# A change to a kernel

A Trainium2 kernel in Tile. Each change is traced through the code before it is run; then its result is given, and at the end why.

## The inputs

From the reference program:

~~~python
D_MODEL = 1024
BATCH = 1
SEQ = 256
DEPTH = 2
CHUNK = 64
N_META = 16
D_CONV = 512
CONV_WIDTH = 31
N_HEADS = 8
Q_LORA = 256
KV_LORA = 128
NOPE_DIM = 64
ROPE_DIM = 32
QK_DIM = NOPE_DIM + ROPE_DIM
V_DIM = 64
ROPE_THETA = 10000.0
Q_BLOCK = 128
N_IN = 2 * D_CONV + Q_LORA + KV_LORA + ROPE_DIM + 2 * D_MODEL
PEER_HEADS = 8
PEER_QDIM = 256
PEER_HALF = PEER_QDIM // 2
N_KEYS = 128
N_EXPERTS = N_KEYS * N_KEYS
PEER_TOPK = 16
PEER_BLOCK = 256
EPS = 1e-6
MASK_VALUE = -1e30
PAD_CHUNK = 2 ** 30
kernel_name = 'hybrid_conv_mla_peer_trunk'
_drawn_inputs = setup_inputs
def setup_inputs(seed: int = 0) -> dict:
    key = jax.random.key(seed)
    ks = jax.random.split(key, 24)
    f32 = jnp.float32
    def w(k, shape, fan_in):
        return jax.random.normal(k, shape, f32) * (fan_in ** -0.5)
    def gain(k, shape):
        return 1.0 + 0.02 * jax.random.normal(k, shape, f32)
    def bias(k, shape):
        return 0.02 * jax.random.normal(k, shape, f32)
    return {
        'x': jax.random.normal(ks[0], (BATCH, SEQ, D_MODEL), f32),
        'meta_tokens': jax.random.normal(ks[1], (N_META, D_MODEL), f32),
        'mix_norm_g': gain(ks[2], (DEPTH, D_MODEL)),
        'w_in': w(ks[3], (DEPTH, D_MODEL, N_IN), D_MODEL),
        'conv_w': w(ks[4], (DEPTH, CONV_WIDTH, D_CONV), CONV_WIDTH),
        'conv_b': bias(ks[5], (DEPTH, D_CONV)),
        'conv_ln_g': gain(ks[6], (DEPTH, D_CONV)),
        'conv_ln_b': bias(ks[7], (DEPTH, D_CONV)),
        'w_conv_out': w(ks[8], (DEPTH, D_CONV, D_MODEL), D_CONV),
        'q_a_norm_g': gain(ks[9], (DEPTH, Q_LORA)),
        'w_uq': w(ks[10], (DEPTH, Q_LORA, N_HEADS * QK_DIM), Q_LORA),
        'kv_a_norm_g': gain(ks[11], (DEPTH, KV_LORA)),
        'w_ukv': w(ks[12], (DEPTH, KV_LORA, N_HEADS * (NOPE_DIM + V_DIM)), KV_LORA),
        'q_norm_g': gain(ks[13], (DEPTH, QK_DIM)),
        'k_norm_g': gain(ks[14], (DEPTH, QK_DIM)),
        'w_mla_out': w(ks[15], (DEPTH, N_HEADS * V_DIM, D_MODEL), N_HEADS * V_DIM),
        'w_out': w(ks[16], (DEPTH, D_MODEL, D_MODEL), D_MODEL),
        'ffn_norm_g': gain(ks[17], (DEPTH, D_MODEL)),
        'peer_wq': w(ks[18], (DEPTH, D_MODEL, PEER_HEADS * PEER_QDIM), D_MODEL),
        'peer_keys': w(ks[19], (DEPTH, PEER_HEADS, 2, N_KEYS, PEER_HALF), PEER_HALF),
        'peer_u': w(ks[20], (DEPTH, N_EXPERTS, D_MODEL), D_MODEL),
        'peer_v': w(ks[21], (DEPTH, N_EXPERTS, D_MODEL), D_MODEL),
    }
def setup_inputs(seed=0):
    import zlib
    import numpy as np
    out = dict(_drawn_inputs(seed))
    spreads = {}
    factors = {'mix_norm_g': 5.042,
     'conv_b': 3.018,
     'conv_ln_g': 5.179,
     'conv_ln_b': 6.083,
     'q_a_norm_g': 8.0,
     'kv_a_norm_g': 8.0,
     'q_norm_g': 8.0,
     'k_norm_g': 8.0,
     'ffn_norm_g': 8.0,
     'peer_wq': 2.835,
     'peer_keys': 2.827,
     'peer_u': 3.112,
     'peer_v': 2.811}
    for name, (base, spread) in spreads.items():
        noise = np.random.default_rng([zlib.crc32(name.encode()), seed]).standard_normal(out[name].shape)
        drawn = base * np.exp(spread * noise) if base else spread * noise
        out[name] = jnp.asarray(drawn.astype(out[name].dtype))
    for name, factor in factors.items():
        out[name] = (out[name] * factor).astype(out[name].dtype)
    return out
~~~

## The kernel

This version passes the check below. Parts that the changes do not touch are left out, as marked.

~~~python
from contextlib import ExitStack
import concourse.bass as bass
import concourse.tile as tile
from concourse import mybir
from concourse._compat import with_exitstack
F32 = mybir.dt.float32
F32R = mybir.dt.float32r
F16 = mybir.dt.float16
I32 = mybir.dt.int32
U32 = mybir.dt.uint32
AF = mybir.ActivationFunctionType
OP = mybir.AluOpType
AX = mybir.AxisListType
PSUM = bass.MemoryType.PSUM
D = 1024
NL = 2
META = 16
T = 272
NH = 8
KW = 31
EPS = 1e-6
NEG = -3.0e38
WS = 16384.0
TAPS = [6, 6, 7, 8] + [9] * 12
KD = 21
# ... lines 26 to 42 stand in the diff
RW = (0.585, 0.51)
C_MIX, C_FFN, C_CW, C_CB, C_LG, C_LB, C_QA, C_KVA, C_QN, C_KN = 0, 8, 16, 140, 144, 148, 152, 154, 155, 156
N_COLS = 157
QT = ((16, 128), (144, 128), (0, 16))
@with_exitstack
def trunk_kernel(ctx: ExitStack, tc: tile.TileContext, a: dict, out: bass.AP, dbg=None, stop=None):
    nc = tc.nc
    V, S, G, PE = nc.vector, nc.scalar, nc.gpsimd, nc.tensor
    ctx.enter_context(tc.manual_schedule())
    pp = ctx.enter_context(tc.tile_pool(name="persist", bufs=1))
    def mm(o, l, r, start, stop):
        PE.matmul(o, l, r, start=start, stop=stop, skip_group_check=True)
    srcs = []
    for l in range(NL):
        srcs += [a["w_in"][l, i] for i in range(14)]
        srcs += [a["w_mla"][l, i] for i in range(2)]
# ... lines 59 to 66 left out
    state = {"dma": 0, "use": 0}
# ... lines 68 to 70 left out
    def dma_to(n):
        while state["dma"] < min(n, len(ring)):
            k = ring[state["dma"]]
            v = k - n_l * NL + 64
            if v in (4, 9):
                r = state["pool"].tile([128, 2, 1024], F32, name="wr5")
            elif v >= 14 and v % 3 == 2:
                r = state["old"](v % 2).rearrange("p (a b) -> p a b", a=2)
            else:
                r = pp.tile([128, 2, 1024], F32, name="wraw", bufs=RAW)
# ... lines 81 to 85 left out
            state["dma"] += 1
    def peek_w(n):
        k = state["use"] + n
        return raws[k // 2][:, k % 2]
    def next_w():
        k = state["use"]
        state["use"] += 1
        if k % 2 == 0:
            if k // 2 in ring:
                dma_to(ring.index(k // 2) + RAW)
            state["w"] = raws[k // 2][:, 0]
            return state["w"]
        state["w"] = raws.pop(k // 2)[:, 1]
        return state["w"]
    hT = pp.tile([128, 8, T], F32, name="hT")
    cols = [pp.tile([128, N_COLS], F32, name=f"cols{l}") for l in range(NL)]
    S.dma_start(cols[0], a["cols"][0])
    dma_to(1)
    for c, n in ((0, 1), (1, 1), (2, 2), (4, 2), (6, 2)):
        nc.sync.dma_start(hT[:, c:c + n], a["hT"][:, c:c + n])
        nc.sync.dma_start(first[0][:, :, c * 128:(c + n) * 128], srcs[0][:, :, c * 128:(c + n) * 128])
    dma_to(RAW)
    warm = pp.tile([128, 1], F32, name="warm")
# ... lines 109 to 113 left out
    ident = pp.tile([128, 128], F32, name="ident")
    V.tensor_scalar(ident, di, 0.0, None, op0=OP.is_equal)
    cs_.close()
    io = pp.tile([128, 128], F32, name="io")
    G.iota(io, pattern=[[1, 128]], base=0, channel_multiplier=0, allow_small_or_imprecise_dtypes=True)
    ioh = pp.tile([128, 128, 2], F16, name="ioh")
    V.tensor_copy(ioh, io[:, :, None].to_broadcast([128, 128, 2]))
    io16 = pp.tile([128, 16, 16], F16, name="io16")
    V.tensor_copy(io16, io[:, 0:16, None].to_broadcast([128, 16, 16]))
    ones = pp.tile([128, 128], F32, name="ones")
    V.memset(ones, 1.0)
    strip = pp.tile([128, 31], F32, name="strip")
    V.memset(strip, 0.0)
    V.memset(strip[:, 15:16], 1.0)
    kone = pp.tile([128, 128], F32, name="kone")
    V.memset(kone, 0.0)
    V.memset(kone.rearrange("p (g x) -> p g x", g=4)[:, :, 8:10], 1.0)
    strip2 = pp.tile([128, 32], F32, name="strip2")
    V.memset(strip2, 0.0)
    V.memset(strip2[0:64, 15:16], 1.0)
    V.memset(strip2[64:128, 16:17], 1.0)
    ec = pp.tile([128, 2], F32, name="ec")
    V.memset(ec[:, 0:1], 0.0)
    V.memset(ec[:, 1:2], EPS)
    for g in range(4):
# ... lines 139 to 145 stand in the diff
    wlo = pp.tile([128, 256], F32, name="wlo")
    def rsqrt(pool, x, shape, y):
        run_all(rsqrt_steps(pool, x, shape, y))
        return y
    def run_all(g):
        for _ in g:
            pass
    RK = 64.0 / 9
    def rsqrt_steps(pool, x, shape, y):
        w = pool.tile([128, T], F32, name="rq_w")
        n = 1
        for s_ in shape[1:]:
            n *= s_
        w = w[:, :n]
        if len(shape) == 3:
            w = w.rearrange("p (a b) -> p a b", a=shape[1])
        V.tensor_scalar(y.bitcast(I32), x.bitcast(I32), -0.5, float(0x5f3759df), op0=OP.mult, op1=OP.add)
        V.tensor_tensor(w, y, y, op=OP.mult)
        V.tensor_tensor(w, w, x, op=OP.mult)
        yield
        V.scalar_tensor_tensor(w, w, -10.0 / 3, w, op0=OP.add, op1=OP.mult)
        V.scalar_tensor_tensor(y, w, 5.0, y, op0=OP.add, op1=OP.mult)
        yield
        V.scalar_tensor_tensor(w, y, -4.5 / 64, y, op0=OP.mult, op1=OP.mult)
        V.tensor_tensor(w, w, x, op=OP.mult)
        V.scalar_tensor_tensor(y, w, 1.5, y, op0=OP.add, op1=OP.mult)
        yield
    def dump(name, ap):
        if dbg is not None and name in dbg:
            nc.sync.dma_start(dbg[name], ap)
    def scaled(xg, l, c, base, c0):
        S.activation(xg[:, c, c0:], hT[:, c, c0:], AF.Copy, scale=cols[l][:, base + c:base + c + 1])
    def square(sq, c, c0):
        S.activation(sq[:, c, c0:], hT[:, c, c0:], AF.Square)
# ... lines 180 to 182 left out
    for l in range(NL):
        last = l == NL - 1
        t0 = META if last else 0
        TQ = T - t0
        qtiles = QT[:2] if last else QT
# ... lines 188 to 200 left out
            def tile(shape, dt, name, **kw):
                return (tw if name in ("sq", "kh", "g0", "g1") else mpa if name in MIXQ else mpb).tile(shape, dt, name=name, **kw)
        zs = ExitStack()
        zp = zs.enter_context(tc.tile_pool(name=f"z{l}", bufs=1, space=PSUM))
# ... lines 205 to 217 left out
        xg, sq = big("xg", [8, T]), big("sq", [8, T])
# ... lines 219 to 222 left out
        qh, kh = pp.tile([128, 8, T], F32, name="xh"), mp.tile([128, 8, T], F32, name="kh")
# ... lines 224 to 227 left out
        for c in range(8):
            if carry:
                V.tensor_add(hT[:, c, carry[2]:], hT[:, c, carry[2]:], carry[0][c])
# ... lines 231 to 233 left out
        for g in range(4):
            g_ = slice(32 * g, 32 * g + 2)
            V.tensor_copy(seln[g_], ident[g_, 32 * g:32 * g + 2, None].to_broadcast([2, 2, 128]))
# ... lines 237 to 241 left out
        else:
            p = zp.tile([128, 512], F32, name="z", bufs=3)
            for _ in range(11):
                mm(p[:, 0:128], ones, ones, True, True)
# ... lines 246 to 256 left out
        def ztile(c0, x=None):
            x = xg if x is None else x
            n = T - c0
            w_ = next_w()
            p = zp.tile([128, 512], F32, name="z", bufs=3)
            for c in range(8):
                mm(p[:, :n], w_[:, c * 128:(c + 1) * 128], x[:, c, c0:], c == 0, c == 7)
            return p[:, :n]
        def ztile2():
            ws = [next_w(), next_w()]
            ps = [zp.tile([128, 512], F32, name="z", bufs=3) for _ in range(2)]
            for c in range(8):
                for w_, p in zip(ws, ps):
                    mm(p[:, :T], w_[:, c * 128:(c + 1) * 128], xg[:, c], c == 0, c == 7)
            return [p[:, :T] for p in ps]
        def sums(dst, src, n):
            for c in range(n):
                mm(dst, ones, src[:, c], c == 0, c == n - 1)
# ... lines 275 to 292 left out
        def attention():
# ... lines 294 to 307 left out
            def qhead(h):
                pq = aps()
                for c in range(2):
                    mm(pq[:, :TQ], wuq[c][:, h * 128:(h + 1) * 128], cq[:, c, t0:], c == 0, c == 1)
# ... lines 312 to 321 left out
            def qsum(h):
                g = 32 * (h % 4)
                mm(st[g:g + 16, t0:], strip[0:96, 15 - h // 4:31 - h // 4], sks[h][0:96, :TQ], False, False)
            def ksum(p):
                mm(st[32 * p:32 * p + 16], strip2[:, 7:23], kps[p], False, p == 3)
# ... lines 327 to 330 left out
            mm(st, kone[64:96], sqr[64:96], True, False)
# ... lines 332 to 352 left out
            for p in range(4):
                pk = aps()
                mm(pk[:, :T], wuk[:, p * 128:(p + 1) * 128], cq[:, 2], True, True)
# ... lines 356 to 364 left out
            S.activation(kh[64:96], kr[64:96, None, :].to_broadcast([32, 8, T]), AF.Copy)
            for i, (q0, n) in enumerate(QT):
                pv = aps()
                mm(pv[:n], cq[:, 2, q0:q0 + n], wuv, True, True)
# ... lines 369 to 377 left out
            for i, (q0, n) in enumerate(QT):
                PE.transpose(pt[:n, i * 128:(i + 1) * 128], ss[:, q0:q0 + n], ident)
# ... lines 380 to 398 left out
            for i, (q0, n) in enumerate(QT):
                PE.transpose(pk[:, q0:q0 + n], rw[:n, i], ident[:n, :n])
# ... lines 401 to 404 left out
            for b in range(2):
                pbs = [aps() for _ in range(4)]
                for g in range(4):
                    g_ = slice(32 * g, 32 * g + 2)
                    mm(pbs[g][:, :T], seln[g_, b], rk[g_], True, True)
# ... lines 410 to 418 left out
            def score(p):
                b = [aps(), aps()]
                pss = [[b[e][:, 0:144] for e in range(2)], [b[e][:, 144:144 + T] for e in range(2)]]
                for e in range(2):
                    for i, (q0, n) in enumerate(QT[:2]):
                        mm(pss[i][e], qh[0:98, 2 * p + e, q0:q0 + n], kh[0:98, 2 * p + e, 0:q0 + n], True, True)
                return pss
            def softmax(p, pss):
# ... lines 427 to 430 left out
                for e in range(2):
                    for i in range(2):
                        V.tensor_reduce(mx[:, 2 * i + e:2 * i + e + 1], pss[i][e], axis=AX.X, op=OP.max)
# ... lines 434 to 448 left out
            def turn(p):
                pr, _ = PR.pop(p)
                p1, p2, p3 = aps(), aps(), aps()
                for e in range(2):
                    PE.transpose(p1[:, e * 256:e * 256 + 128], pr[0][:, e, 16:144], ident)
                    PE.transpose(p1[:, e * 256 + 128:e * 256 + 256], pr[1][:, e, 16:144], ident)
                for e in range(2):
                    PE.transpose(p2[:, e * 128:e * 128 + 128], pr[1][:, e, 144:272], ident)
                for e in range(2):
                    PE.transpose(p3[0:16, e * 256:e * 256 + 128], pr[0][:, e, 0:16], ident)
                    PE.transpose(p3[0:16, e * 256 + 128:e * 256 + 256], pr[1][:, e, 0:16], ident)
# ... lines 460 to 468 left out
            def mix(p):
                t1, t2, t3 = TP.pop(p)
                po = aps()
                def o_(e):
                    return po[e * 64:e * 64 + 64, 16:272]
                def hs(e):
                    return slice((2 * p + e) * 64, (2 * p + e) * 64 + 64)
                for e in range(2):
                    mm(o_(e), vt[0][:, hs(e)], t1[:, e], True, False)
                for e in range(2):
                    mm(o_(e)[:, 128:256], vt[1][:, hs(e)], t2[:, e], False, False)
                for e in range(2):
                    mm(o_(e), vt[2][0:16, hs(e)], t3[:, e], False, True)
                return po
            def out_(p, po):
                S.activation(oo[:, 0, p, 16:], po[:, 16:272], AF.Copy)
                rests.append((p, po))
            def rest():
                while rests:
                    p, po = rests.pop()
                    V.tensor_tensor(oo[:, 1, p, 16:], po[:, 16:272], oo[:, 0, p, 16:].bitcast(F32), op=OP.subtract)
            def meta_score():
                pm = aps()
                pmv = pm[0:16, 0:128].rearrange("p (h k) -> p h k", h=8)
                for h in range(NH):
                    mm(pmv[:, h], qh[0:98, h, 0:16], kh[0:98, h, 0:16], True, True)
                return pmv
            def meta_softmax(pmv):
                sm_ = mp.tile([16, 8, 16], F32, name="sm_")
                V.tensor_tensor(sm_, pmv, sc[0:16, 2, :, None].to_broadcast([16, 8, 16]), op=OP.mult)
                mxm = mp.tile([16, 8], F32, name="mxm")
                V.tensor_reduce(mxm, sm_, axis=AX.X, op=OP.max)
                V.tensor_tensor(sm_, sm_, mxm[:, :, None].to_broadcast([16, 8, 16]), op=OP.subtract)
                S.activation(sm_, sm_, AF.Exp)
                V.tensor_reduce(mxm, sm_, axis=AX.X, op=OP.add)
                V.reciprocal(mxm, mxm)
                V.tensor_tensor(sm_, sm_, mxm[:, :, None].to_broadcast([16, 8, 16]), op=OP.mult)
                return sm_
            def meta_turn(sm_):
                pt = aps()
                for h in range(NH):
                    PE.transpose(pt[0:16, h * 16:h * 16 + 16], sm_[:, h], ident[0:16, 0:16])
# ... lines 511 to 513 left out
            def meta_mix(tm):
                po = aps()
                for h in range(NH):
                    mm(po[(h % 2) * 64:(h % 2) * 64 + 64, (h // 2) * 16:(h // 2) * 16 + 16],
                       vt[2][0:16, h * 64:h * 64 + 64], tm[:, h], True, True)
                pov = po[:, 0:64].rearrange("p (c t) -> p c t", c=4)
                S.activation(oo[:, 0, :, 0:16], pov, AF.Copy)
                return pov
            def meta_rest(pov):
                V.tensor_tensor(oo[:, 1, :, 0:16], pov, oo[:, 0, :, 0:16].bitcast(F32), op=OP.subtract)
            for x in range(11):
                p = x // 2
                if x % 2 == 0:
                    if p < 4:
                        ps = score(p)
                    if p >= 2:
                        po = mix(p - 2)
                    yield
                    if p >= 2:
                        out_(p - 2, po)
# ... lines 534 to 538 left out
                else:
# ... lines 540 to 542 left out
                    if not last:
# ... lines 544 to 554 left out
                    if not last and x == 1:
# ... lines 556 to 558 left out
            if not last:
# ... lines 560 to 566 left out
        def conv(n, cs=(0, 1, 2, 3)):
            for _ in range(n):
# ... lines 569 to 579 left out
        def conv2():
# ... lines 581 to 587 left out
            for _ in range(2):
# ... lines 589 to 598 left out
        def high(i, n):
            w_ = peek_w(n)
# ... lines 601 to 609 left out
            elif x in (0, 1):
                if not xhs_:
                    xhs_.append(pp.tile([128, 8 * T], F32, name="xh"))
# ... lines 613 to 617 left out
            parts[i] = hi.bitcast(F32R), lo.bitcast(F32R), w_
            S.activation(parts[i][0], w_, AF.Copy)
            if i in (21, 23, 25, 27):
                S.activation(parts[i][1], w_, AF.Copy, scale=-1.0)
        def low(i):
            hi, lo, w_ = parts[i]
            if i in (21, 23, 25, 27):
                G.dma_start(lo, w_, accum_op=OP.add)
            else:
                (G if i in (20, 22, 24, 26) else V).tensor_tensor(lo, w_, hi.bitcast(F32), op=OP.subtract)
        def three(i, p, xs, wc, cs, first, end, mid=None):
            hi, lo, _ = parts[i]
            for c in cs:
                s_ = slice((wc + c) * 128, (wc + c + 1) * 128)
                mm(p, hi[:, s_], xs[0][:, c, t0:], c == first, False)
                mm(p, lo[:, s_], xs[0][:, c, t0:], False, False)
                mm(p, hi[:, s_], xs[1][:, c, t0:], False, c == end)
# ... lines 635 to 644 left out
        def layernorm():
# ... lines 646 to 651 left out
            mm(st[:, :TQ], ones, tot, True, True)
# ... lines 653 to 656 left out
            for c in range(4):
                V.tensor_tensor(acc[:, c, t0:], acc[:, c, t0:], mu[:, :TQ], op=OP.subtract)
# ... lines 659 to 663 left out
            mm(st2[:, :TQ], ones, sqa[:, 0, t0:], True, True)
# ... lines 665 to 683 left out
            for c in range(4):
                V.tensor_tensor(uu[:, 1, c, t0:], acc[:, c, t0:], uu[:, 0, c, t0:].bitcast(F32), op=OP.subtract)
# ... lines 686 to 696 left out
        w_, z = next_w(), zp.tile([128, 512], F32, name="z", bufs=3)[:, :T]
        for c in range(8):
            e = 64 * (c % 2)
            mm(z[e:e + 64], w_[:, c * 128 + 64:(c + 1) * 128], xg[:, c], c < 2, c >= 6)
# ... lines 701 to 707 left out
        def taps(n, m, cs=(0, 1, 2, 3)):
            conv(n, cs)
            for _ in range(m):
# ... lines 711 to 713 left out
        for c in range(4):
# ... lines 715 to 731 left out
            if c == 2:
                xnh = big("uk", [8, T], F32R)
                xnl = mp.tile([128, 8, T], F32, name="un").bitcast(F32R)
                for k in range(8):
                    S.activation(xnh[:, k, t0:], xg[:, k, t0:], AF.Copy)
                    V.tensor_tensor(xnl[:, k, t0:], xg[:, k, t0:], xnh[:, k, t0:].bitcast(F32), op=OP.subtract)
# ... lines 738 to 751 left out
        for i in range(16):
# ... lines 753 to 783 left out
            else:
# ... lines 785 to 788 left out
                for _ in range((2, 0, 3, 0, 2)[lnk]):
# ... lines 790 to 815 left out
        xh = pp.tile([128, 8, T], F32, name="xh").bitcast(F32R)
        xl = mp.tile([128, 8, T], F32, name="kh").bitcast(F32R)
        def merge(i, ps):
            mgs = [mp.tile([128, T], F32, name="az", bufs=2)[:, :TQ] for _ in range(2)]
            for f, mg in enumerate(mgs):
# ... lines 821 to 823 left out
                S.activation(xh[:, c, t0:], mg, AF.Copy)
            for f, mg in enumerate(mgs):
                c = 2 * i + f
                V.tensor_tensor(xl[:, c, t0:], mg, xh[:, c, t0:].bitcast(F32), op=OP.subtract)
# ... lines 828 to 837 left out
        xp = (xh, xl)
        p2 = [zp.tile([128, 512], F32, name="z", bufs=3)[:, :TQ] for _ in range(2)]
# ... lines 840 to 842 left out
        xg, sq = big("xg", [8, T]), big("sq", [8, T])
        def residual(i):
            V.tensor_add(hT[:, i, t0:], hT[:, i, t0:], p2[i])
        xq = [mp.tile([128, 8, T], F32, name=f"g{x}", tag=f"g{x}").bitcast(F32R) for x in range(2)]
        def normal(i):
            scaled(xg, l, i, C_FFN, t0)
            S.activation(xq[0][:, i, t0:], xg[:, i, t0:], AF.Copy)
            V.tensor_tensor(xq[1][:, i, t0:], xg[:, i, t0:], xq[0][:, i, t0:].bitcast(F32), op=OP.subtract)
# ... lines 851 to 865 left out
        if stop == f"mix{l}":
            dump(stop, hT)
# ... lines 868 to 875 left out
        sp = scs.enter_context(tc.tile_pool(name=f"s{l}", bufs=1, space=PSUM, side="right"))
# ... lines 877 to 879 left out
        if not last:
# ... lines 881 to 893 left out
        def scores(i, qT_):
            p = sp.tile([128, 512], F32, name="sc", bufs=2)
            for k, (q0, n) in enumerate(QT[:2]):
                mm(p[:, k * 128:(k + 1) * 128], qT_[:, q0:q0 + n], keys[:, i], True, True)
            if not last:
                if i % 4 == 3:
                    ohp["m"] = sp.tile([128, 512], F32, name="scm")
                    for q in range(4):
                        mm(ohp["m"][32 * q:32 * q + 32, 0:128], qms[i // 4][:, q], keys[:, i - 3 + q], True, True)
            ps = [p[:, 0:128], p[:, 128:256]]
            if i >= 12:
                p_, ps[0] = ps[0], mp.tile([128, 128], F32, name="scs", bufs=4)
                S.activation(ps[0], p_, AF.Copy)
                if not last and i == 15:
                    m_, ohp["m"] = ohp["m"], mp.tile([128, 128], F32, name="tkm")
                    S.activation(ohp["m"], m_[:, 0:128], AF.Copy)
# ... lines 910 to 916 left out
            if not last and i % 4 == 3:
                rows.append((svm[:, i // 4], sim[:, i // 4], ohp["m"][:, 0:128], mp.tile([128, 128], F32, name="tkw2")))
# ... lines 919 to 921 left out
        def second(v_, i_, nh, scale, iv, tsd):
            r2 = ohp["r"]
# ... lines 924 to 933 left out
            S.activation(tx, it[:, :, :, None].to_broadcast([128, 2 * nh, 16, 16]), AF.Copy)
            cand = rt("cand", [nh, NC_])
            v0, v1 = v_[:, :, 0], v_[:, :, 1]
            V.tensor_tensor(cand[:, :, 0:16], v0[:, :, 0:1].to_broadcast([128, nh, 16]), v1, op=OP.add)
            for a0, n, w, o in ((1, 2, 8, 16), (3, 4, 4, 32)):
                V.tensor_tensor(cand[:, :, o:o + n * w].rearrange("p h (a b) -> p h a b", a=n),
                                v0[:, :, a0:a0 + n, None].to_broadcast([128, nh, n, w]),
                                v1[:, :, None, 0:w].to_broadcast([128, nh, n, w]), op=OP.add)
            V.tensor_tensor(cand[:, :, 48:50], v0[:, :, 7:8].to_broadcast([128, nh, 2]), v1[:, :, 0:2], op=OP.add)
            V.tensor_tensor(cand[:, :, 50:58], v0[:, :, 8:16], v1[:, :, 0:1].to_broadcast([128, nh, 8]), op=OP.add)
            yield
            ts, po = rt("ts", [nh * 16]), rt("po", [nh * 16], I32)
            for h in range(0, nh, 2):
                top16([(ts[:, 16 * x:16 * x + 16], po[:, 16 * x:16 * x + 16].bitcast(U32), cand[:, x],
# ... lines 948 to 951 left out
            V.tensor_tensor(ce, t3, t3[:, :, 0:1].to_broadcast([128, nh, 16]), op=OP.subtract)
# ... lines 953 to 958 left out
            W_.tensor_scalar(q3, po, 3, None, op0=OP.logical_shift_right)
            W_.tensor_scalar(q2, po, 2, None, op0=OP.logical_shift_right)
            W_.tensor_copy(nf, po)
# ... lines 962 to 970 left out
            V.tensor_reduce(sm, tsd, axis=AX.X, op=OP.add)
            V.reciprocal(sm, sm)
            V.tensor_tensor(tsd, tsd, sm[:, :, None].to_broadcast([128, nh, 16]), op=OP.mult)
# ... lines 974 to 976 left out
            V.tensor_tensor(e4, io16[:, None].to_broadcast(full), ab[:, :, None, :].to_broadcast(full), op=OP.is_equal)
# ... lines 978 to 982 left out
            e3 = e3.rearrange("p (q h) x -> p q h x", q=2)
            V.tensor_tensor(iv.rearrange("p q (h s) -> p q h s", h=nh), e3[:, :, :, 0:16], e3[:, :, :, 16:32], op=OP.add)
            yield
        def heads(k, b):
            if b == 0:
                ohp["ef"] = ohp["r"].tile([128, 4, 128], F32, name="ef")
                ohp["ew"] = ohp["r"].tile([128, 8, 2, 16], F32, name="ew")
            s_ = slice(8 * b, 8 * b + 8)
            o_ = slice(64 * b, 64 * b + 64)
            yield from second(sv[:, k, s_].rearrange("p (h s) b -> p h s b", s=2),
                              si[:, k, s_].rearrange("p (h s) b -> p h s b", s=2), 4, rsT[:, k:k + 1],
                              ohp["ef"][:, 0:2, o_], ohp["ew"][:, 4 * b:4 * b + 4, 1])
        ohp = {}
        r2s = ExitStack()
        ohp["r"] = r2s.enter_context(tc.tile_pool(name=f"r2{l}", bufs=1, side="right"))
        es = ExitStack()
# ... lines 999 to 1010 stand in the diff
        qms = {}
        xh = pp.tile([128, 8, T], F32, name="xh")
        for i in range(16):
            if 16 + i in parts:
                next_w()
                z = zp.tile([128, 512], F32, name="z", bufs=3)[:, :TQ]
                three(16 + i, z, xq, 0, range(8), 0, 7)
            else:
                z = ztile(t0)
            for k in {0: (2, 3), 1: (5,), 2: (4,), 3: (7,), 4: (6,), 5: (9,), 6: (8,), 7: (11,), 8: (10,)}.get(i, ()):
                high(16 + k, k - i - 1)
                low(16 + k)
            if i in EPLACE:
                k, n = early_[l][EPLACE[i][0]], EPLACE[i][1]
                raws[k] = (two(n).rearrange("p (a b) -> p a b", a=2) if n else
                           ep.tile([128, 2, 1024], F32, name=f"we{i}"))
# ... lines 1027 to 1029 left out
            if not last:
# ... lines 1031 to 1041 left out
            if i == 4 and not last:
                rsm = mp.tile([128, T], F32, name="sk", bufs=2)[:, 0:128]
                V.tensor_copy(rsm.rearrange("p (t h) -> p t h", h=8), rs[:, 0:16, None].to_broadcast([128, 16, 8]))
            if i == 8:
                pr_ = sp.tile([128, 512], F32, name="st")
                rsT = rpool.tile([128, 3], F32, name="rsT")
                nr = 2 if last else 3
                for k, (q0, n) in enumerate(QT[:2]):
                    PE.transpose(pr_[:, k * 128:(k + 1) * 128], rs[:, q0 - t0:q0 - t0 + n], ident)
                if not last:
                    PE.transpose(pr_[:, 256:384], rsm, ident)
            if i == 9:
                V.tensor_copy(rsT[:, 0:nr], pr_[:, 0:nr * 128].rearrange("p (k x) -> p k x", x=128)[:, :, 0])
            if i >= 8 and early and next(early, "end") == "end":
                early = None
                numbers(ohp["ew"], ohp["ef"], 0)
                spread(0, 0, nc.sync)
            if 4 <= i < 12:
                c = i - 4
                G.tensor_tensor(xh[:, c, t0:], xg[:, c, t0:], rs, op=OP.mult)
        if early:
            run_all(early)
            numbers(ohp["ew"], ohp["ef"], 0)
            spread(0, 0, nc.sync)
        scores(15, pend)
        h8 = lambda x: x.rearrange("p (h s) -> p h s", h=8)
        dump("sv", sv)
        dump("si", si)
        dump("hT", hT)
# ... lines 1071 to 1076 stand in the diff
        xs_ = ExitStack()
        xp = xs_.enter_context(tc.tile_pool(name=f"X{l}", bufs=1))
        X = [xp.tile([128, JS, N], F32, name="X")]
        def xr_(a, b, s_=slice(None)):
            ps = [(X[0][:, a:min(b, JS), s_], a, min(b, JS))] if a < JS else []
            if b > JS:
                a = max(a, JS)
                ps.append((X[1][:, a - JS:b - JS, s_], a, b))
            return ps
        def xj(j):
# ... lines 1087 to 1093 stand in the diff
        ws = ExitStack()
        pW = ws.enter_context(tc.tile_pool(name=f"W{l}", bufs=1, space=PSUM, side="right"))
        done = {"t": 0, "j": 0, "g": 0, "x": pW, "v": 0, "n": 0, "w": 0, "k": 0}
        def x_steps(i):
            q0, n = toks[i]
            xs = vac[i] = gp.tile([128, 1024], F32, name="va", bufs=2)
            S.activation(xs.rearrange("p (c t h) -> p c t h", c=8, t=n),
                         xh[:, :, q0:q0 + n, None].to_broadcast([128, 8, n, 128 // n]), AF.Copy)
            yield
            xrs[i] = gp.tile([128, 1024], F32, name="xr", bufs=2)
            for d in range(2):
                p = done["x"].tile([128, 512], F32, name="wp", bufs=2)
                for c in range(4):
                    k = 4 * d + c
                    PE.transpose(p[:, c * 128:(c + 1) * 128], xs[:, k * 128:(k + 1) * 128], ident)
                S.activation(xrs[i][:, d * 512:(d + 1) * 512], p, AF.Copy)
            yield
        def sum_heads(i):
            n = toks[i][1]
            done["p"] = pG.tile([128, 512], F32, name="xp")[:, 0:8 * n].rearrange("p (c t) -> p c t", c=8)
            for c in range(8):
                mm(done["p"][:, c], vac[i][:, c * 128:(c + 1) * 128], zs_[n], True, True)
        def put_back(i):
            h_ = hT[:, :, toks[i][0]:toks[i][0] + toks[i][1]]
            V.tensor_tensor(h_, h_, done["p"], op=OP.add)
        def routes():
            r2 = ohp["r"]
            if not last:
# ... lines 1122 to 1128 left out
            numbers(ohp["ew"], ohp["ef"], 1)
            spread(0, 1)
            for g in range(1, len(GROUPS[l])):
                spread(g, 0)
                spread(g, 1)
            done["g"] = 1
# ... lines 1135 to 1138 left out
            for k in range(2):
# ... lines 1140 to 1142 left out
                ew, ef = ohp["ew"], ohp["ef"]
                ts = ew[:, :, 1]
# ... lines 1145 to 1147 left out
                V.scalar_tensor_tensor(h8(ef[:, 3]), ts, WS, h8(ef[:, 2]), op0=OP.mult, op1=OP.subtract)
                if k == 0:
                    if not last:
                        yield
                        im = r2.tile([128, 2, 16], F32, name="im")
                        yield from second(mv, mi, 1, rsT[:, 2:3], im, iww[-1][:, :, 1])
                        V.scalar_tensor_tensor(iww[-1].bitcast(I32)[:, 0, 0], im[:, 0], 128.0, im[:, 1], op0=OP.mult, op1=OP.add)
                for _ in range(LAG[l][k]):
                    yield
                p = pW.tile([128, 512], F32, name="wp", bufs=2)
                for q in range(4):
                    PE.transpose(p[:, q * 128:(q + 1) * 128], ef[:, q], ident)
# ... lines 1160 to 1162 left out
        def wbuild():
            B0, B1 = n0 // 4, 64
            full = [128, 2, 128, 2]
            def pairs(q, b):
                return (idxT[:, q, 4 * b:4 * b + 4].rearrange("p (b t) -> p b t", t=2)[:, :, None, :]
                        .to_broadcast(full))
            def hots(b):
                E = [ohp["p"].tile(full, F16, name=f"ohE{q}", bufs=3) for q in range(2)]
                A_ = [ohp["p"].tile(full, F16, name=f"ohA{q}", bufs=3) for q in range(2)]
                for q in range(2):
                    V.tensor_tensor(E[q], ioh[:, None].to_broadcast(full), pairs(q, b), op=OP.is_equal)
# ... lines 1174 to 1178 left out
            def put(b4, p):
                J = done["j"]
# ... lines 1181 to 1186 left out
                done["t"] = 4 * b4 - n0 + 4
            done["w"] = 1
# ... lines 1189 to 1193 left out
            for b in range(B0, B1):
                A_, B_ = cur.pop(0)
                p = pW.tile([128, 512], F32, name="wp", bufs=2).rearrange("p (t j) -> p t j", t=4)
                for t in range(4):
                    for q in range(2):
                        mm(p[:, t], A_[q][:, t // 2, :, t % 2], B_[:, t // 2, :, t % 2], t + q == 0, t + q == 4)
# ... lines 1200 to 1204 left out
                yield
            put(B1 - 1, prev)
            yield
        mts, xhs = ExitStack(), ExitStack()
        def bg():
            yield from routes()
            r2s.close()
            rp.close()
            X.append(xhs.enter_context(tc.tile_pool(name=f"Xh{l}", bufs=1, side="right")).tile(
                [128, 128 - JS, N], F32, name="Xh"))
            ohp["g"] = mts.enter_context(tc.tile_pool(name=f"gl{l}", bufs=1, side="right"))
            oh = ExitStack()
            ohp["p"] = oh.enter_context(tc.tile_pool(name=f"oh{l}", bufs=1, side="right"))
            yield from wbuild()
            oh.close()
        jobs = [(i, m) for i, (_, n) in enumerate(toks) for m in range(n)]
# ... lines 1221 to 1227 stand in the diff
                if not free or k >= len(jobs):
                    return
                at = free.pop(0)
                if at in ("sq", "kh", "g0", "g1"):
                    g_ = two(at)
                elif not done["v"] and J0 + 3 * (k + 2) / RU[l][0] < at[1]:
                    g_ = x2[:, at[0] * N:at[0] * N + 2048]
                else:
                    return
                done["k"] += 1
                i, m = jobs[k]
                bufs[k], where[k] = g_, at
                if done["v"]:
                    G.tensor_copy(warm[0:1], state["w"][0:1, 0:1])
                G.indirect_dma_start(out=g_, out_offset=None, in_=a[f"uv{l}"],
                                     in_offset=bass.IndirectOffsetOnAxis(
                                         ap=iww[i].bitcast(I32)[:, m // 16, 0, m % 16:m % 16 + 1], axis=0))
            def add(i, m, r):
                s_ = m % 16
                m_ = am[i][:, m // 16, s_:s_ + 1]
                if m == 0:
                    V.tensor_scalar(vac[i], r, m_, None, op0=OP.mult)
# ... lines 1250 to 1263 stand in the diff
                m_ = am[i][:, m // 16, m % 16:m % 16 + 1]
                V.scalar_tensor_tensor(u_, u_, 1.0, xrs[i], op0=OP.mult, op1=OP.mult, accum_out=m_)
                yield
                if k:
                    add(*prev)
                    free.append(where.pop(k - 1))
                    gather()
                    if m == 3 and i:
                        (give if last else sum_heads)(i - 1)
                    if m == 5 and i:
                        (give_out if last else put_back)(i - 1)
                yield
                S.activation(m_, m_, AF.Gelu_apprx_tanh)
                S.activation(m_, m_, AF.Copy, scale=iww[i][:, m // 16, 1, m % 16:m % 16 + 1])
                prev = (i, m, r)
                yield
# ... lines 1280 to 1283 left out
        def some_gathers(r):
            nonlocal due
            due += r
            while due >= 1:
                due -= 1
                done["n"] += 1
                next(gs_, None)
        def evac(j0, A_):
            td, n = done["t"], A_.shape[1]
            x_ = xr_(j0, j0 + n)[0][0]
            if td < N:
                S.activation(x_[:, :, td:], A_[:, :, td:], AF.Gelu_apprx_tanh)
            if td:
                tmp = ohp["g"].tile([128, 3, N], F32, name="gl", bufs=2)[:, :n, :td]
                S.activation(tmp, A_[:, :, :td], AF.Gelu_apprx_tanh)
                V.tensor_tensor(x_[:, :, :td], tmp, x_[:, :, :td], op=OP.mult)
            done["j"] = j0 + n
# ... lines 1301 to 1303 left out
        for j in range(128):
# ... lines 1305 to 1307 left out
            for x, n in EPLACE.values():
                if n and j == 2 * EARLY[x] + 2:
                    done["free"].append(n)
                    done["gather"]()
            if jj == 0:
                late = A_
                A_ = pA.tile([128, 512], F32, name="A", bufs=5)[:, :3 * N].rearrange("p (j t) -> p j t", j=3)
            w_ = next_w()
            if jj == 1 and late is not None:
                evac(j - 4, late)
            for c in range(8):
                mm(A_[:, jj], w_[:, c * 128:(c + 1) * 128], xh[:, c, d0:], c == 0 and jj == 0, c == 7)
            dw += RW[l] if done["w"] else RB if done["g"] else 1
# ... lines 1321 to 1324 left out
                some_gathers(LULL[l][2] if LULL[l][0] <= j < LULL[l][1] else RU[l][j >= JE])
        run_all(b_)
        evac(126, A_[:, 0:2])
        ws.close()
        as2.close()
        vs, vs2 = ExitStack(), ExitStack()
        pV = vs.enter_context(tc.tile_pool(name=f"V{l}", bufs=1, space=PSUM, side="right"))
        pX = done["x"] = vs2.enter_context(tc.tile_pool(name=f"X{l}", bufs=1, space=PSUM))
        done["v"] = 1
        LJ = 128 - 2 * LASTP
        tail = 0 if last else 3
        rv = (3 * nj + 3 - done["n"] - 3 * tail) / (LJ - (8 if last else tail))
        if last:
            mts.close()
            tps = ExitStack()
            tpp = state["pool"] = tps.enter_context(tc.tile_pool(name="tp", bufs=1, side="right"))
# ... lines 1341 to 1347 stand in the diff
            def split(j):
                w_ = peek_w(j - (state["use"] - u0))
                x_ = j // 2 % 2 if j < 20 else (j - j // 4) % 3
                if x_ == 2:
                    if not spare:
                        spare.append(tpp.tile([128, 2, 1024], F32, name="wr5"))
                    hi, lo = [spare[0][:, x].bitcast(F32R) for x in range(2)]
                elif x_:
                    hi, lo = [tpp.tile([128, 1024], F32, name=x).bitcast(F32R) for x in ("vh", "vl")]
# ... lines 1357 to 1365 stand in the diff
                for h in hs:
                    mm(po[h], a_, w_[:, 512 * h:512 * h + 512], s0, end)
            def narrow(a_, w_, s0=False, end=False):
                for g in range(4):
# ... lines 1370 to 1393 stand in the diff
                if j % 4 == 0:
                    dma_to(ring.index(state["use"] // 2) + RAW + 1 + (j >= 28))
                w_ = next_w()
                four.append((j, w_))
                if three_parts(j):
                    hi, lo, ah, al = cut.pop(j)
# ... lines 1400 to 1406 stand in the diff
                    four = []
                if j == LJ // 2:
                    for c in range(8):
# ... lines 1410 to 1416 stand in the diff
                some_gathers(rv if j < LJ - tail else 3)
            run_all(gs_)
            vs2.close()
            split(127)
            ws_ = [next_w() for _ in range(2 * LASTP)]
            for j in range(LJ, 128):
                narrow(xj(j), ws_[j - LJ], False, j == 127)
            obs = two("sq").rearrange("p (n x) -> p n x", x=256)
# ... lines 1425 to 1431 stand in the diff
                        hi, lo, ah, al = cut[j]
# ... lines 1433 to 1439 stand in the diff
                for x in range(2):
                    ob = obs[:, 2 * h + x]
                    if x:
                        S.activation(ob, po[h][:, 256:512], AF.Copy)
                    else:
                        V.tensor_copy(ob, po[h][:, 0:256])
                    (S if x else nc.sync).dma_start(
                        out[0, 128:256, 512 * h + 256 * x:512 * h + 256 * x + 256], ob)
            tps.close()
        else:
            pos = [pV.tile([128, 512], F32, name=f"po{i}") for i in range(4)]
            pov = [pos[3 - c // 2][:, c % 2 * 256:c % 2 * 256 + N] for c in range(8)]
            for j in range(LJ):
                w_ = next_w()
                for c in range(8):
                    mm(pov[c], w_[:, c * 128:(c + 1) * 128], xj(j), j == 0 and c % 2 == 0, False)
                some_gathers(rv if j < LJ - tail else 3)
            run_all(gs_)
            vs2.close()
            ws_ = [next_w() for _ in range(2 * LASTP)]
            for c in range(8):
                if c == 5:
                    sum_heads(len(toks) - 1)
                    put_back(len(toks) - 1)
                for j in range(LJ, 128):
                    mm(pov[c], ws_[j - LJ][:, c * 128:(c + 1) * 128], xj(j), False, j == 127)
            carry = (pov, vs, d0)
            mts.close()
        xhs.close()
        if last:
# ... lines 1470 to 1472 left out
        if stop == f"peer{l}":
            dump(stop, hT)
            return
def _layout(inputs):
# ... lines 1477 to 1481 left out
    a["hT"] = c(h.T.reshape(8, 128, T).transpose(1, 0, 2))
# ... lines 1483 to 1487 left out
    def tiles(w, n):
        L, K, N = w.shape
        w = (w.reshape(L, K // 128, 128, N // (128 * n), n, 128).transpose(0, 3, 2, 4, 1, 5)
             .reshape(L, N // (256 * n), 2, 128, 1024))
# ... lines 1492 to 1497 left out
    L = w.shape[0]
# ... lines 1499 to 1531 left out
def kernel(**inputs):
# ... lines 1533 to 1536 left out
    aps = {k: nc.dram_tensor(k, v.shape, mybir.dt.from_np(v.dtype), kind="ExternalInput").ap()
# ... lines 1538 to 1543 left out
~~~

## The check

Each version is built for the chip and then run in the instruction-level simulator with its race detector on. The run must end, and the outputs must be finite and agree with the reference within bounds. A version can fail by a data race, a semaphore race, a deadlock, NaN or inf, wrong values, a read of memory that it has not written, or a refusal by the build. The simulator fills memory that was never written with NaN and refuses most reads of bytes that still belong to an earlier tile. Tile gives a tile its slot at its first write; tiles of one tag take their slots in the order in which the code first writes them, while other ready work may be reordered; a deadlock over slots is found when the kernel is built. The race detector takes semaphore waits and drains, with what follows from them, as order. Queue order serves between TensorE's matmuls and transposes, except in the row-tile case below; on another engine it does not order a compute instruction's write after an earlier compute instruction's read, whatever the distance. It also counts as data races, when nothing orders them, two engines on one PSUM bank and 32-partition quadrant, reads included; two matmuls from different row tiles of one tiling mode into one bank and quadrant; and two Pool instructions in which different Q7 cores both read or both write the same 16 partitions, the cores being counted from each operand's start partition. A wait on an engine's compute instruction covers its earlier compute instructions. Most reads of SBUF or PSUM bytes last written under another tensor's name are refused, padding included.

## Change 1, to the kernel above

~~~diff
--- before.py
+++ after.py
@@ -26,17 +26,17 @@
 TPG = (10, 11, 12, 13, 14, 15)
 SCALE = 96 ** -0.5
 NC_ = 58
-GROUPS = ((64, 32), (64, 32))
+GROUPS = ((64, 32), (64, 32, 8))
 EARLY = (0, 1, 2, 3, 8, 10, 12, 14, 16)
 EPLACE = {1: (4, None), 4: (0, "kh"), 5: (5, None), 7: (6, None), 8: (7, None), 9: (1, "sq"), 11: (8, None), 12: (2, "g0"), 13: (3, "g1")}
-JS = 63
+JS_ = (63, 66)
 MIXQ = {"xg", "uk", "qr", "rq_w", "rq_x", "rq_ym", "tkw0", "tkw1", "tkw2", "tkm", "sk", "scs", "qm",
         "wq0", "wq1", "seln", "upad", "acc", "sqa", "g0", "g1"}
 LASTP = 2
 RU = ((1.75, 1.45), (1.65, 1.33))
 JE = 30
 LULL = ((40, 48, 1.0), (0, 0, 0))
-XS = ((11, 7), (24, 20), (37, 33), (50, 46))
+XS = (((11, 7), (24, 20), (37, 33), (50, 46)), ((10, 6), (24, 20), (38, 34), (52, 48)))
 J0 = 3
 LAG = ((6, 5), (10, 3))
 RB = 0.85
@@ -139,7 +139,7 @@
         V.memset(ec[32 * g:32 * g + 8, 0:1], EPS / 256)
         V.memset(ec[32 * g:32 * g + 8, 1:2], 0.0)
     zs_ = {}
-    for n in (64, 32, 16):
+    for n in (64, 32, 16, 8):
         zs_[n] = pp.tile([128, n], F32, name=f"zs{n}")
         V.tensor_reduce(zs_[n], ident.rearrange("p (t h) -> p t h", t=n), axis=AX.X, op=OP.add)
     idxT = pp.tile([128, 3, 256], F16, name="idxT")
@@ -999,12 +999,18 @@
         ep = es.enter_context(tc.tile_pool(name=f"e{l}", bufs=1, side="right"))
         early = heads(0, 0)
         toks = [(META + sum(GROUPS[l][:g]), n) for g, n in enumerate(GROUPS[l])] + ([] if last else [(0, 16)])
-        iww = [pp.tile([128, n // 16, 2, 16], F32, name=f"iww{i}") for i, (_, n) in enumerate(toks)]
+        iww = [pp.tile([128, max(n // 16, 1), 2, min(n, 16)], F32, name=f"iww{i}") for i, (_, n) in enumerate(toks)]
         def numbers(ew, ef, x):
             h4 = lambda q: ef[:, q, 64 * x:64 * x + 64].rearrange("p (h s) -> p h s", h=4)
             V.scalar_tensor_tensor(ew.bitcast(I32)[:, 4 * x:4 * x + 4, 0], h4(0), 128.0, h4(1), op0=OP.mult, op1=OP.add)
         def spread(g, x, e=G):
             q0, n = toks[g]
+            if n == 8:
+                if x:
+                    for b in range(2):
+                        e.dma_start(iww[g].rearrange("(y b) o q s -> b y (o q) s", b=2)[b],
+                                    ohp["ew"][q0 - META:q0 - META + n, :, :, 8 * b:8 * b + 8])
+                return
             e.dma_start(iww[g][:, n // 32 * x:n // 32 * (x + 1)], ohp["ew"][q0 - META:q0 - META + n, 4 * x:4 * x + 4])
         behind = []
         pend = None
@@ -1071,6 +1077,7 @@
         scs.close()
         zs.close()
         mixs.close()
+        JS = JS_[l]
         d0 = META + sum(GROUPS[l])
         N = T - d0
         n0 = 256 - N
@@ -1087,7 +1094,7 @@
             return X[j >= JS][:, j - JS * (j >= JS)]
         gp = xs_.enter_context(tc.tile_pool(name=f"ga{l}", bufs=1))
         xrs, vac = {}, {}
-        am = [gp.tile([128, n // 16, 16], F32, name=f"am{i}") for i, (_, n) in enumerate(toks)]
+        am = [gp.tile([128, max(n // 16, 1), 16], F32, name=f"am{i}") for i, (_, n) in enumerate(toks)]
         as2 = ExitStack()
         pG = xs_.enter_context(tc.tile_pool(name=f"G{l}", bufs=1, space=PSUM))
         pA = as2.enter_context(tc.tile_pool(name=f"A{l}", bufs=1, space=PSUM))
@@ -1221,7 +1228,7 @@
         nj = len(jobs)
         def gathers():
             bufs, where = {}, {}
-            free = done["free"] = list(XS)
+            free = done["free"] = list(XS[l])
             x2 = X[0].rearrange("p j t -> p (j t)")
             def gather():
                 k = done["k"]
@@ -1250,14 +1257,15 @@
                 else:
                     V.scalar_tensor_tensor(vac[i], r, m_, vac[i], op0=OP.mult, op1=OP.add)
             done["gather"] = gather
-            for _ in range(len(XS)):
+            for _ in range(len(XS[l])):
                 gather()
             yield from x_steps(0)
             nx = iter(())
             for k, (i, m) in enumerate(jobs):
-                if m == 4 and i + 1 < len(toks):
+                m0 = 8 if last else 4
+                if m == m0 and i + 1 < len(toks):
                     nx = x_steps(i + 1)
-                if m in (4, 10):
+                if m in (m0, m0 + 6):
                     next(nx, None)
                 g_ = bufs.pop(k)
                 u_, r = g_[:, 0:1024], g_[:, 1024:]
@@ -1341,7 +1349,7 @@
             axy = pp.tile([128, 8 * T], F32, name="xh")
             po = [pV.tile([128, 512], F32, name=f"po{i}") for i in range(3)]
             cut = {}
-            state["old"] = lambda x: X[0].rearrange("p j t -> p (j t)")[:, 13 * N * x:13 * N * x + 2048]
+            state["old"] = lambda x: X[0].rearrange("p j t -> p (j t)")[:, 14 * N * x:14 * N * x + 2048]
             spare = []
             def three_parts(j):
                 return j >= 3 and (j % 2 == 1 if j < 20 else j % 4 > 0)
@@ -1357,9 +1365,9 @@
                 else:
                     hi, lo = [axy[:, 1024 * x:1024 * x + 1024].bitcast(F32R) for x in range(2)]
                 ah, al = [tpp.tile([128, 128], F32, name=x, bufs=3).bitcast(F32R) for x in ("ah", "al")]
-                S.activation(ah, xj(j)[:, 32:160], AF.Copy)
+                S.activation(ah, xj(j)[:, N - 128:N], AF.Copy)
                 S.activation(hi, w_, AF.Copy)
-                V.tensor_tensor(al, xj(j)[:, 32:160], ah.bitcast(F32), op=OP.subtract)
+                V.tensor_tensor(al, xj(j)[:, N - 128:N], ah.bitcast(F32), op=OP.subtract)
                 V.tensor_tensor(lo, w_, hi.bitcast(F32), op=OP.subtract)
                 cut[j] = hi, lo, ah, al
             def wide(a_, w_, hs, s0=False, end=False):
@@ -1370,24 +1378,28 @@
                     mm(po[2][32 * g:32 * g + 32, 0:256], a_[:, 0:32], w_[:, 256 * g:256 * g + 256], s0, end)
             def give(i):
                 q0, n = toks[i]
-                k = 128 // n
-                w = 1024 // k
+                k = min(128 // n, 4)
+                w, e = 1024 // k, 128 // k
                 p = pG.tile([128, 512], F32, name="xp")[:, 0:w]
                 for g in range(k):
-                    mm(p[n * g:n * g + n], zs_[n], vac[i][:, w * g:w * g + w], True, False)
+                    mm(p[e * g:e * g + n], zs_[n], vac[i][:, w * g:w * g + w], True, False)
                 for x in range(w // 128):
                     for g in range(k):
-                        mm(p[n * g:n * g + n, 128 * x:128 * x + 128], hT[:, g * w // 128 + x, q0:q0 + n], ident,
+                        mm(p[e * g:e * g + n, 128 * x:128 * x + 128], hT[:, g * w // 128 + x, q0:q0 + n], ident,
                            False, x == w // 128 - 1)
                 done["p"] = p
             def give_out(i):
                 q0, n = toks[i]
-                k = 128 // n
-                w = 1024 // k
+                k = min(128 // n, 4)
+                w, e = 1024 // k, 128 // k
                 ob = vac[i][:, 0:w]
-                S.activation(ob, done["p"], AF.Copy)
+                if e == n:
+                    S.activation(ob, done["p"], AF.Copy)
+                else:
+                    for g in range(k):
+                        S.activation(ob[e * g:e * g + n], done["p"][e * g:e * g + n], AF.Copy)
                 for g in range(k):
-                    S.dma_start(out[0, q0 - META:q0 - META + n, w * g:w * g + w], ob[n * g:n * g + n])
+                    S.dma_start(out[0, q0 - META:q0 - META + n, w * g:w * g + w], ob[e * g:e * g + n])
             four = []
             u0 = state["use"]
             for j in range(LJ):
@@ -1400,7 +1412,7 @@
                     for a_, b in ((ah, hi), (al, hi), (ah, lo)):
                         wide(a_, b, (0, 1))
                 else:
-                    wide(xj(j)[:, 32:160], w_, (0, 1), j == 0)
+                    wide(xj(j)[:, N - 128:N], w_, (0, 1), j == 0)
                 if j % 4 == 3:
                     for x, y in four:
                         narrow(xj(x), y, x == 0)
@@ -1410,7 +1422,7 @@
                         mm(po[c // 4][:, c % 4 * 128:c % 4 * 128 + 128], hT[:, c, 144:272], ident, False, False)
                     for x in range(2):
                         for g in range(4):
-                            mm(po[2][32 * g:32 * g + 32, 128 * x:128 * x + 128], hT[:, 2 * g + x, 112:144], ident,
+                            mm(po[2][32 * g:32 * g + 32, 128 * x:128 * x + 128], hT[:, 2 * g + x, d0:d0 + 32], ident,
                                False, False)
                 if three_parts(j + 3):
                     split(j + 3)
@@ -1425,7 +1437,7 @@
             ob = obs[:, 4]
             V.tensor_copy(ob, po[2][:, 0:256])
             for g in range(4):
-                nc.sync.dma_start(out[0, 96:128, 256 * g:256 * g + 256], ob[32 * g:32 * g + 32])
+                nc.sync.dma_start(out[0, d0 - META:128, 256 * g:256 * g + 256], ob[32 * g:32 * g + N - 128])
             for h in range(2):
                 for j in range(LJ, 128):
                     if j in cut:
@@ -1433,7 +1445,7 @@
                         for a_, b in ((ah, hi), (al, hi), (ah, lo)):
                             wide(a_, b, (h,), False, j == 127 and b is lo)
                     else:
-                        wide(xj(j)[:, 32:160], ws_[j - LJ], (h,))
+                        wide(xj(j)[:, N - 128:N], ws_[j - LJ], (h,))
                 if h == 0:
                     give(len(toks) - 1)
                     give_out(len(toks) - 1)
~~~

### Trace

1. The hunks, in order.
- Constants: `GROUPS[1]` gains a group of 8. `JS` becomes `JS_[l]`, 63 or 66. `XS` becomes per layer.
- `zs_[8]`: a new `[128, 8]` persistent tile.
- `iww` takes shape `[128, 1, 2, 8]` for n = 8, and `spread` gets a two-DMA branch with every second partition.
- `JS = JS_[l]` is set before `X` is made. `am` takes `max(n // 16, 1)`.
- `gathers`: `XS[l]`, and `m0 = 8 if last else 4` moves the `x_steps(i + 1)` calls.
- `state["old"]`: stride 14 * N instead of 13 * N.
- `split`, `wide`: columns `N - 128:N`.
- `give`, `give_out`: k is capped at 4, with partition pitch e.
- hT columns `d0:d0 + 32`, and output rows from `d0 - META`.

2. Sizes in layer 1. d0 = 16 + 104 = 120, N = 152, n0 = 104, B0 = 26. `A_` needs 3 * 152 = 456 columns, within 512. X[0] is 66 * 152 * 4 = 40128 B against 63 * 160 * 4 = 40320 B before; Xh holds 62 * 152, less than 65 * 160. Does an `evac` triple straddle JS? 66 is a multiple of 3, so `xr_(j0, j0 + n)[0][0]` holds all of it. `state["old"](1)` covers 14 * 152 = 2128 to 4176; `old(0)` ends at 2048. No overlap.

3. Output columns. `N - 128:N` is 24:152, tokens 144 to 271, which matches `hT[:, c, 144:272]`. `narrow` takes columns 0:32, tokens 120 to 151, which matches `hT[..., d0:d0 + 32]`. Rows 104:128 come from `ob[32 * g:32 * g + N - 128]`, 24 rows per group. These agree.

4. X gather slots in layer 1. A slot spans 2048 / 152 = 13.5 rows: 10 to 23, 24 to 37, 38 to 51, 52 to 65. The last ends at 7904 + 2048 = 9952, below 10032. The first `gather()` tests 3 + 6/1.65 = 6.64 < 6, which is false, so slot (10, 6) is dropped and k stays 0. Is any job left without a buffer? Slots 24, 38 and 52 take jobs 0, 1 and 2; "kh", "sq", "g0", "g1" join at j = 2, 4, 6, 8, so at least four slots stay alive.

5. Could `evac` overwrite a slot before its reader is emitted? For slot 52, k is at most 22 (3 + 3 * 24/1.65 = 46.6 < 48). Its `add` lies near next number 2 + 69 + 2 = 73. Row 52 goes with j0 = 51 at j = 55. Through j = 54, 27 * 1.65 + 25 * 1.33 = 77.8 nexts have been granted, so the reader comes first. Slot 38: k at most 15, needs 52, against 57.8 by j = 39. Both hold, taking the start at `J0`; the line that tests it is left out.

6. `spread` for n = 8. `"(y b) o q s -> b y (o q) s"` at b gives 64 partitions of step 2, 2 * 8 elements each. The source `ew[96:104, :, :, 8b:8b + 8]` is 8 * 8 * 2 * 8 = 1024 elements, the same count in the same order. Partition = 16t + 2h + b, which agrees with the `128 // n` = 16 copies that `x_steps` makes and with `zs_[8]`. The partition step lies in dim 0, as the Trainium skill's DMA page demands. It runs only for x = 1, after both `numbers` calls. `am` is indexed with m < 8 and fits.

7. `give(2)`: k = 4, w = 256, e = 32. `mm(p[32 * g:32 * g + 8], zs_[8], ...)` starts on column tiles 0, 32, 64, 96. `give_out` copies only the written 8 rows of each quadrant, so no unwritten PSUM is read. For n = 32, e = n and the old form returns; for n = 64, k = 2 and e = 64. Sound.

8. Slots of "va", bufs=2. With three groups, `x_steps(2)` needs the slot of `vac[0]`. `vac[0]` is last read by `give_out(0)` at i = 1, m = 5. `x_steps(2)` starts at i = 1, m = 8, later in emission. This is what m0 = 8 buys. Does pX have room? pV has 3 banks, pG 1, pX 2: six of eight.

9. When is `x_steps(2)` emitted? It stands at job k = 64 + 8 = 72, about next number 2 + 3 * 72 + 1 = 219. The U phase grants 27 * 1.65 + 98 * 1.33 = 174.9. So it falls in the V phase. There rv = (3 * 104 + 3 - 175)/(124 - 8), about 1.2, so it comes near V j = 36. Before the change layer 1 had two groups, and its only later `x_steps` was at job 4, early in the U phase.

10. What does it read? `S.activation(xs..., xh[:, :, q0:q0 + n, None]..., AF.Copy)` with q0 = 112 reads the `xh` made by `xh = pp.tile([128, 8, T], F32, name="xh")` before the query loop. Is that tile still alive at V j = 36? Before the V loop stands `axy = pp.tile([128, 8 * T], F32, name="xh")`, same pool, same tag. `pp` has bufs=1 and this call gives no other number. So `axy` needs the one slot of `xh`.

11. When is `axy` first written? `split(j)` goes to its else branch when x_ = 0. For j = 3, 3 // 2 % 2 = 1, "vh". For j = 5, 5 // 2 % 2 = 0, and `three_parts(5)` is true: `hi, lo = axy[...]`, then `S.activation(hi, w_, AF.Copy)`. `if three_parts(j + 3): split(j + 3)` emits split(5) at V j = 2, where nexts stand near 179. That is some forty jobs' steps before number 219. Lines between are left out, but they cannot close a gap from 179 to 219.

12. Consequence. The slot of `xh` is released only after all its accessors, and one is the ScalarE copy of `x_steps(2)`. The first write of `axy` is a ScalarE copy emitted earlier, under `tc.manual_schedule()`. The write waits for the release; the release waits for a read behind it in the same engine's order, and ScalarE is strict FIFO. That is a cycle over the slot, found at build. If the slot were given over early instead, the read would meet bytes of another tile and be refused.

13. Does anything copy the needed columns earlier? `x_steps(1)` at job 8 copies tokens 80 to 111 only. Nothing printed takes 112:120 of `xh` before split(5). The finding stands.

14. Weighing. Shapes, columns, gather slots and the n = 8 layout close. The moved `x_steps(2)` reads `xh` after `axy` has claimed its only slot, on every schedule in emission order. The forecast is a slot deadlock at build, with a refused stale read as the second possibility.

Verdict before the run: it deadlocks (chance of passing: 7 in 100).

### Result

The version deadlocked.

~~~text
DeadlockException: Deadlock detected!
Tile xh_13078 (needed by I-13112, InstActivation from kernel.py::1369) is waiting for a slot of tag 'xh' (without tag= or offset=, a tile's tag is its name) of pool 'persist' (bufs=1); all of that tag's slots are held by xh_9353.
Tile sq_13155 (needed by I-13159, InstDMACopy from kernel.py::1249) is waiting for a slot of tag 'sq' (without tag= or offset=, a tile's tag is its name) of pool 'two1' (bufs=1); all of that tag's slots are held by sq_12990.
Tile wraw_13207 (needed by I-13208, InstDMACopy from kernel.py::84) is waiting for a slot of tag 'wraw' (without tag= or offset=, a tile's tag is its name) of pool 'persist' (bufs=4); all of that tag's slots are held by wraw_13036, wraw_13082, wraw_13140, wraw_13142.
If the tiles on a line above must be live at the same time, raise bufs= for their tag or give some of them another tag.
  line 1552, in kernel: with tile.TileContext(nc) as tc:
~~~

## Trying a fix

Steps 9 to 12 found this: xh_13078 is `axy`, first written by the ScalarE copy at line 1369, and xh_9353 is the query `xh`, which `x_steps(2)` must still read. The sq and wraw waits are likely consequences queued behind it.

~~~diff
--- before.py
+++ after.py
@@ -1095,4 +1095,7 @@
         gp = xs_.enter_context(tc.tile_pool(name=f"ga{l}", bufs=1))
         xrs, vac = {}, {}
+        xk = kone[:, 0:64].rearrange("p (c t) -> p c t", c=8)
+        if last:
+            S.activation(xk, xh[:, :, d0 - 8:d0], AF.Copy)
         am = [gp.tile([128, max(n // 16, 1), 16], F32, name=f"am{i}") for i, (_, n) in enumerate(toks)]
         as2 = ExitStack()
@@ -1105,6 +1108,7 @@
             q0, n = toks[i]
             xs = vac[i] = gp.tile([128, 1024], F32, name="va", bufs=2)
+            src = xk if last and i == len(toks) - 1 else xh[:, :, q0:q0 + n]
             S.activation(xs.rearrange("p (c t h) -> p c t h", c=8, t=n),
-                         xh[:, :, q0:q0 + n, None].to_broadcast([128, 8, n, 128 // n]), AF.Copy)
+                         src[:, :, :, None].to_broadcast([128, 8, n, 128 // n]), AF.Copy)
             yield
             xrs[i] = gp.tile([128, 1024], F32, name="xr", bufs=2)
~~~

The eight columns 112 to 119 are saved in 64 columns of `kone` before the U loop, so no read of `xh` follows the first write of `axy`. The printed use of `kone` is in attention, finished by then, and no space is added. `va` and `xr` slots of group 0 are free before `x_steps(2)`. The risks are a left-out use of `kone` and a fault in the n = 8 path that the deadlock hid. Chance of passing: 77 in 100.

The patched version passed the check.

The pass confirms that the early copy removes the late read of `xh`, and so cures the fault; the patched version was not run on a chip. It costs one more ScalarE copy and columns 0 to 63 of `kone`, whose later use in left-out lines the try had to guess at. The fixed `d0 - 8` and the shape of `xk` must be mended if the last group's size changes.

## Why change 1 failed

The rule that decides is that a slot of a bufs=1 tag passes on only when every access to its holder is done, while ScalarE keeps the order of the code under `tc.manual_schedule()`. The first part is Tile's slot rule; the Trainium skill's PSUM page gives ScalarE's queue as strict FIFO.

In the kernel before the change, layer 1 had two groups, and `x_steps(1)` at job 4 (number 15) read `xh` in the U loop.

On a chip. The build stops while the instructions are being ordered, so no program exists and nothing reaches a chip.

The trace in hindsight. The forecast was right. Steps 9 to 12 decided it.

Step 11 is about two too high in "nexts stand near 179": `split(5)` comes before that trip's `some_gathers`, so 174.9 plus 2 trips at 141/116 gives 177. Its "some forty jobs' steps" are 41 nexts, about 14 jobs. The conclusion is unaffected.

Steps 5, 9 and 11 assume that the granting starts at `J0`, a left-out line; step 11 also spans other left-out lines. The result settles that nothing there removes the cycle, and that step 12's alternative, a refused stale read, did not come first. The failing version never ran the n = 8 layout of steps 6 and 7; the patched version keeps that layout and passed.

To carry over. When a change adds a group to an interleaved loop, recompute the trip at which its last read of a shared tile is emitted, and check that no later tile of the same bufs=1 tag is written first.
